# Hybrid gated linear recurrence and dilated attention block with squared-ReLU MLP

A Trainium2 kernel in Tile, and a series of changes to it. Each change is traced through the code, then its result is given.

The kernel computes a layer in which a convolution with a gated linear recurrence and a windowed attention feed one output projection, followed by a squared-ReLU MLP and a final normalisation. Most fp32 products are made from three matmuls on hi and lo parts (as in `mm3`), and the attention half of the output projection and most of the MLP use seven block products in place of eight. The attention runs as five passes `i` of four steps `u`, with other work put in between by `fill` and by the lists in `plan`. TensorE, ScalarE, VectorE and GpSimd keep the order of the code, as does the sync queue inside the attention loop. Work tiles share a few tags, chiefly `g` (25 slots of [128, 512]) and `g8` (2 boxes of eight such planes), and a tile gets its slot at its first write once an earlier holder's last reader is done.

## The inputs

The reference program's inputs, by name, type and shape:

~~~text
x: float32 [1, 512, 1024]
attn_norm_g: float32 [1, 1024]
w_in: float32 [1, 1024, 2560]
conv_w: float32 [1, 4, 512]
conv_b: float32 [1, 512]
lru_wa_fwd: float32 [1, 8, 64, 64]
lru_ba_fwd: float32 [1, 512]
lru_wx_fwd: float32 [1, 8, 64, 64]
lru_bx_fwd: float32 [1, 512]
lru_lam_fwd: float32 [1, 512]
lru_wa_bwd: float32 [1, 8, 64, 64]
lru_ba_bwd: float32 [1, 512]
lru_wx_bwd: float32 [1, 8, 64, 64]
lru_bx_bwd: float32 [1, 512]
lru_lam_bwd: float32 [1, 512]
rel_bias: float32 [32, 8]
norm_rnn_g: float32 [1, 512]
norm_attn_g: float32 [1, 512]
w_out: float32 [1, 1024, 1024]
mlp_norm_g: float32 [1, 1024]
w_up: float32 [1, 1024, 4096]
w_down: float32 [1, 4096, 1024]
final_norm_g: float32 [1024]
~~~

## The kernel

This version passes the check below. Parts that the changes do not touch are left out, as marked.

~~~python
import math
from collections import deque
from contextlib import ExitStack
import numpy as np
import concourse.bass as bass
import concourse.tile as tile
from concourse import mybir
from concourse._compat import with_exitstack
from concourse.masks import make_identity
FT = mybir.dt.float32
FR = mybir.dt.float32r
AF = mybir.ActivationFunctionType
OP = mybir.AluOpType
P = 128
S = 512
D = 1024
KD = D // P
NH = 8
DH = 64
NBUCK = 32
MAXD = 1024
PATTERNS = ((128, 1), (512, 4), (2048, 16))
EPS = 1e-6
LRU_C = 8.0
NEG = -1e30
DFF = 4096
NF = DFF // P
PRE = 6
SC = (20, 21, 22, 23, 24, 25, 26, 27, 40, 41, 43, 45, 47, 49, 51, 53)
HF = NF // 2
NQ = HF // 4
TH = S // 2
NL = 3
WN = 160
NBC = NH * 2 * S // P
NK = TH + WN
OC = (256, 640)
VEC = {}
# ... lines 39 to 44 left out
NVEC = _o
STEPS = (
    "n0 n1 n2 4:11 4:t1 n3 4:t2 4:21 4:22 4:t3 8:11 8:t1 4:t4 8:21 8:t2 8:22 8:t3 12:11 12:t1 8:t4 12:t2 12:22 12:t3 12:21 12:t4",
    "0:11 0:t1 0:21 0:t2 0:22 0:t3 8:11 8:t1 0:t4 8:21 8:t2 8:22 8:t3 12:11 12:t1 8:t4 12:21 12:t2 12:22 12:t3 4:11 4:t1 12:t4 4:t2 4:22 4:t3 4:21 4:t4")
QUADS = ((4, 8, 12), (0, 8, 12, 4))
ON_ACT = {(h, f, k) for h in range(2) for f in QUADS[h] if (h, f) != (0, 4) for k in ("21", "22", "t3", "t4")}
OSEQ = ("11", "s2", "s3", "s4", "21", "s1", "22")
def up_steps(h):
    return [("n", int(s[1:])) if s[0] == "n" else (s.split(":")[1], int(s.split(":")[0])) for s in STEPS[h].split()]
def up_quadrants(w, f):
    a = w[f:f + 4].reshape(2, 2, P, 2, S).transpose(3, 0, 2, 1, 4)
    w[f:f + 4] = a.reshape(4, P, 2 * S).copy()
def bias_layout(rel_bias):
# ... lines 58 to 76 left out
    return np.concatenate([rel_bias[pos].T.reshape(P, NBC), np.tile(logm, NH).reshape(P, NBC)], axis=1)
@with_exitstack
def hybrid_kernel(ctx: ExitStack, tc, xw0, xw, xn, w_in, w_v, w_out, w_up, w_dn, gates, vecs, bias, fg, out):
    nc = tc.nc
    consts = ctx.enter_context(tc.tile_pool(name="consts", bufs=1))
    big = ctx.enter_context(tc.tile_pool(name="big", bufs=1))
    stream = ctx.enter_context(tc.tile_pool(name="stream", bufs=3))
    work = ctx.enter_context(tc.tile_pool(name="work", bufs=1))
    dram = ctx.enter_context(tc.tile_pool(name="dram", bufs=1, space=bass.MemoryType.DRAM))
    psum = ctx.enter_context(tc.tile_pool(name="psum", bufs=1, space=bass.MemoryType.PSUM))
    ctx.enter_context(tc.manual_schedule(engines={nc.tensor.engine, nc.scalar.engine, nc.vector.engine, nc.gpsimd.engine}))
    act = nc.scalar.activation
    stt = nc.vector.scalar_tensor_tensor
    NG = 25
    def g_(name, dt=FT, shape=(P, S)):
        return work.tile(list(shape), dt, name=name, tag="g", bufs=NG)
    def box(name, dt=FT):
        return work.tile([P, 8, S], dt, name=name, tag="g8", bufs=2)
    def twin(name):
        return work.tile([P, 2, S], FT, name=name, tag="g2", bufs=2)
    def small(name, w):
        return work.tile([P, w], FT, name=name, tag="sm%d" % w, bufs=8)
    def ps_(name, tag):
        return psum.tile([P, S], FT, name=name, tag=tag, bufs={"pj": 4, "gs": 2, "et": 2}[tag])
    def f(t):
        return t.bitcast(FT)
    vt = consts.tile([P, NVEC], FT, name="vt")
    def vec(n, i):
        return vt[:, VEC[n] + i:VEC[n] + i + 1]
    epsb = consts.tile([P, 1], FT, name="epsb")
    nc.vector.memset(epsb, EPS)
    ident = consts.tile([P, P], FT, name="ident")
    make_identity(nc, ident)
    mhalf = consts.tile([P, 4], FT, name="mhalf")
    nc.gpsimd.memset(mhalf, -0.5)
    warm = consts.tile([P, 1], FT, name="warm")
    act(warm, epsb, AF.Exp)
# ... lines 114 to 117 left out
    def softplus_consts():
        ts, tt = nc.gpsimd.tensor_scalar, nc.gpsimd.tensor_tensor
        lam = vt[:, VEC["lam"]:VEC["lam"] + 8]
        e8, sp, z, z2, pl = [small(n, 8) for n in ("e8", "sp8", "z8", "z28", "pl8")]
        cneg = consts.tile([P, 8], FT, name="cneg")
        chalf = consts.tile([P, 8], FT, name="chalf")
# ... lines 124 to 174 left out
    C_G, C_V, C_QK, C_WO, C_WA, C_UP = 4, 8, 12, 20, 24, 31
    raws, splits = {}, {}
    st = {"rc": 0}
    def ublock(h, b, f):
        return w_up[h * HF + f + {"11": 0, "12": 1, "21": 2, "22": 3}[b]]
# ... lines 180 to 185 left out
    def oblock(b):
        return w_out[1, int(b[1]) - 1, int(b[0]) - 1]
    def wblock(h, b, q):
        return w_dn[h, int(b[1]) - 1, (int(b[0]) - 1) * NQ + q]
    plain = deque(i for i, c in enumerate(chunks) if c is not None and not (isinstance(c, tuple) and (c[1][0] in "st" or c[0] == "o" and c[1] != "11")))
    def emit_dma():
        if plain:
            i = plain.popleft()
            r = stream.tile([P, 1024], FT, name="wraw", tag="wraw", bufs=3)
# ... lines 195 to 197 left out
    ON_DVE = (4, 7, 8, 9)
# ... lines 199 to 201 left out
    def conv_hi(i):
        if i < len(chunks):
            i = swap.get(i, i)
            hi = stream.tile([P, 1024], FR, name="whi", tag="whi", bufs=4)
# ... lines 206 to 217 left out
    def conv_lo(i):
        if i < len(chunks):
# ... lines 220 to 224 left out
            lo = stream.tile([P, 1024], FR, name="wlo", tag="wlo", bufs=4)
# ... lines 226 to 254 left out
    def feed(c, k):
        if k == 2:
            conv_hi(c + 3)
        elif k == 4:
            conv_lo(c + 3)
    def feed_q(c, k):
        if k == 1:
            conv_hi(c + 3)
        elif k == 5:
            conv_lo(c + 3)
    def mm3(o, a, b, first, last, on=False):
        nc.tensor.matmul(o, lhsT=a[0], rhs=b[0], start=bool(first), stop=False, skip_group_check=on)
        nc.tensor.matmul(o, lhsT=a[0], rhs=b[1], start=False, stop=False, skip_group_check=on)
        nc.tensor.matmul(o, lhsT=a[1], rhs=b[0], start=False, stop=bool(last), skip_group_check=on)
    gwr = {}
    def gate_load(t):
        gwr[t] = g_("gwr", shape=(P, 4 * DH))
        nc.sync.dma_start(gwr[t], gates[t])
    h_hi = big.tile([P, KD, S], FR, name="h_hi", tag="bigA")
    h_lo = big.tile([P, KD, S], FR, name="h_lo", tag="bigB")
    XW, XG = S + 3 * P, S + KD
    ag = consts.tile([P, KD], FT, name="ag")
    xwt, w3, w3b = [], [], []
    for k in range(KD):
        if 4 <= k < 7:
            xwt.append(stream.tile([P, 1024], FT, name="wraw", tag="wraw", bufs=3)[:, :XW])
        else:
            xwt.append(work.tile([P, 1024], FT, name="tw", tag="tw", bufs=4)[:, :XW if k else XG + 3 * P])
# ... lines 283 to 317 left out
    def sq(k):
        sqx[k] = g_("sqx")
        act(sqx[k], xwt[k][:, :S], AF.Square)
    def addsq(k):
        nc.vector.tensor_tensor(sqx[0], sqx[0], sqx.pop(k), op=OP.add)
# ... lines 323 to 337 left out
    def hk(k):
        return (h_hi[:, k, :], h_lo[:, k, :])
    def wk(c, k):
        if c < 3 or (c, k) == (3, 0):
            return tuple(t[:, c * P:(c + 1) * P] for t in w3[k])
        hi, lo = splits[c]
        return (hi[:, k * P:(k + 1) * P], lo[:, k * P:(k + 1) * P])
    def fan(t, c, n, w):
        base = t[:, c:c + 1]
        return bass.AP(tensor=base.tensor, offset=base.offset, ap=[base.ap[0]] + ([[1, n]] if n > 1 else []) + [[0, w]])
    def rows_of(cols, tag):
        pr = ps_("prow", tag)
        for tt in range(4):
            nc.tensor.transpose(pr[:, tt * P:(tt + 1) * P], cols(tt), ident)
        return pr
    def rstd_cols(ssc, n):
        v = small("rv", 4)
        nc.vector.tensor_scalar(v, ssc, 1.0 / n, EPS, op0=OP.mult, op1=OP.add)
        r = consts.tile([P, 4], FT, name="rcol_%d" % st["rc"])
# ... lines 357 to 359 left out
    def row_tile(cols, tag):
        pr = rows_of(lambda tt: fan(cols, tt, 1, P), tag)
        r = g_("rrow")
        act(r, pr, AF.Copy)
        return r
    def turned(ss, tag):
        pc = ps_("pcs", tag)
        for tt in range(4):
            nc.tensor.transpose(pc[:, tt * P:(tt + 1) * P], ss[:, tt * P:(tt + 1) * P], ident)
        return pc
    def row_sums(pc):
        c = small("cs", 4)
        nc.vector.tensor_reduce(c, pc.rearrange("p (t c) -> p t c", t=4), axis=mybir.AxisListType.X, op=OP.add)
        return c
# ... lines 374 to 383 left out
    for k in range(KD):
        if k < 2:
            for i, (a, b) in enumerate(((0, 0), (0, 1), (1, 0))):
                for t in range(3):
                    nc.tensor.matmul(pxr[t], lhsT=wk(t, k)[a], rhs=hk(k)[b], start=i == 0 and k == 0, stop=False)
# ... lines 389 to 395 left out
    bt = consts.tile([P, 2 * NBC], FT, name="bt")
    nbd = dram.tile([NH, 2 * S], FT, name="nbd")
    def bias_prep():
        stt(bt[:, :NBC], bt[:, :NBC], -1.0, bt[:, NBC:], op0=OP.mult, op1=OP.subtract)
        nc.gpsimd.dma_start(bass.AP(tensor=nbd.tensor, offset=nbd.offset, ap=[[NBC, P], [1, NBC]]), bt[:, :NBC])
    tws = {}
    def load_tw(h, v):
        t = work.tile([P, 1024], FT, name="tw", tag="tw", bufs=4)[:, :2 * WN + TH + P]
        b = nbd.offset + h * 2 * S
        nc.sync.dma_start(t[:, WN:WN + TH + P], bass.AP(tensor=nbd.tensor, offset=b, ap=[[1, P], [1, TH + P]]))
        k = TH - WN - v
        nc.sync.dma_start(bass.AP(tensor=t.tensor, offset=t.offset, ap=[t.ap[0], [WN + TH + P, 2], [1, WN]]),
                          bass.AP(tensor=nbd.tensor, offset=b + S + k, ap=[[1, P], [P - 1 + v - k, 2], [1, WN]]))
        tws[h, v] = t
    def by_parity(t):
        return t.rearrange("p (s n) -> p s n", s=2)
    def in_turn(t):
        return t.rearrange("p (n s) -> p s n", s=2)
    halves = (slice(0, 64), slice(64, 128))
    xc, gt, gact = {}, {}, {}
    xrt = {}
    def conv_a(t, pp):
        xr = g_("xr")
        nc.vector.tensor_tensor(in_turn(xr), by_parity(pp), by_parity(rstd), op=OP.mult)
        if t == 0:
            xcb.append(box("xc"))
        c = xcb[0][:, t, :]
        act(c, xr, AF.Identity, scale=vec("w2", t), bias=vec("cb", t))
        xrt[t], xc[t] = xr, c
    def conv_b(t):
        xr, c = xrt.pop(t), xc[t]
        stt(c[:, 2:], xr[:, :S - 2], vec("w0", t), c[:, 2:], op0=OP.mult, op1=OP.add)
        stt(c[:, 1:], xr[:, :S - 1], vec("w1", t), c[:, 1:], op0=OP.mult, op1=OP.add)
# ... lines 429 to 431 left out
    def swapped(o, t):
        for b in range(2):
            nc.sync.dma_start(o[halves[1 - b]], t[halves[b]])
        return o
    PG = ("gs", "et", "gs", "et", "pj", "pj", "pj", "gs", "et", "gs", "et", "pj", "pj", "pj", "pj", "gs")
    def lru_gates():
        tags = iter(PG)
        for t in range(4):
            for j in range(2):
                pg = [ps_("pg", next(tags)) for _ in range(2)]
                for d in range(2):
                    for b in range(2):
                        c = slice((2 * d + j) * DH, (2 * d + j + 1) * DH)
                        nc.tensor.matmul(pg[d][halves[b ^ d]], lhsT=gwr[t][halves[b], c], rhs=xc[t][halves[b]], start=True, stop=True)
                for d in range(2):
                    m = 2 * d + j
                    gact[t, m] = g_("ga")
                    act(gact[t, m], pg[d], AF.Sigmoid, bias=vec(("ba0", "bx0", "ba1", "bx1")[m], t))
    def lru_x(t):
        for m, x in ((1, xc[t]), (3, xcs.pop(t))):
            o = gact[t, m]
            nc.vector.tensor_tensor(o, o, x, op=OP.mult)
        del gwr[t], xc[t]
    lru_a, lab = {}, []
    def lru_exp(t):
        if not lab:
            lab.append(box("la"))
        for d in range(2):
            r = gact[t, 2 * d]
            a = lab[0][:, 2 * t + d, :]
            act(a, r, AF.Exp, scale=cneg[:, d * 4 + t:d * 4 + t + 1])
            act(r, r, AF.Tanh, scale=chalf[:, d * 4 + t:d * 4 + t + 1])
            lru_a[t, d] = a
    def lru_sqrt(t):
        for d in range(2):
            act(gact[t, 2 * d], gact[t, 2 * d], AF.Sqrt)
    def lru_gelu(t):
        act(gt[t], gt[t], AF.Gelu_apprx_tanh)
    def scan_ops(t):
        hs = []
        def one(d):
            def pre():
                r, ix, a = gact[t, 2 * d], gact.pop((t, 2 * d + 1)), lru_a[t, d]
                stt(r, a, 1.0, r, op0=OP.add, op1=OP.mult)
                nc.vector.tensor_tensor(ix, ix, r, op=OP.mult)
                hs.append(ix)
            def run():
                r, ix, a = gact.pop((t, 2 * d)), hs.pop(), lru_a.pop((t, d))
                if d == 0:
                    nc.vector.tensor_tensor_scan(r, a, ix, 0.0, op0=OP.mult, op1=OP.add)
# ... lines 482 to 487 left out
        def pre1():
            keep = hs.pop()
            p1()
            hs.append(keep)
            hs[0], hs[1] = hs[1], hs[0]
        def keep_hs():
            r1()
            hs[1] = swapped(g_("hs"), hs[1])
            scanned[t] = hs
# ... lines 497 to 499 left out
        def both():
            hs, g = scanned.pop(t), gt.pop(t)
            nc.gpsimd.tensor_tensor(hs[0], hs[0], hs[1], op=OP.add)
            nc.gpsimd.tensor_tensor(by_parity(g), by_parity(g), in_turn(hs[0]), op=OP.mult)
            yrnn[t] = g
# ... lines 505 to 508 left out
    def y_sq(y, half):
        t = g_("ysq")
        act(t, y, AF.Square)
        pend.setdefault(half, deque()).append(t)
# ... lines 513 to 518 left out
    def y_hi(k, y):
        ycat[k] = (g_("yh", FR), g_("yl", FR))
        act(ycat[k][0], y, AF.Copy, scale=vec("yg", k))
    def y_lo(k, y):
        hi, lo = ycat[k]
        stt(lo, y, vec("yg", k), f(hi), op0=OP.mult, op1=OP.subtract)
# ... lines 525 to 527 left out
    def rnn_cols():
        rc[0] = rstd_cols(col_sums(ssy[0]), S)
# ... lines 530 to 542 left out
    def gate_evac(t, p):
        g = g_("gt")
        nc.vector.tensor_tensor(g, p, rstd, op=OP.mult)
        gt[t] = g
    def weave(main, sub, first, step):
        for n, th in enumerate(main):
            th()
            if sub and n >= first and (n - first) % step == 0:
                sub.popleft()()
    def xmm(ks):
        for k in ks:
            mm3(pxr[3], wk(3, k), hk(k), False, k == KD - 1)
# ... lines 555 to 585 left out
    def gate_done(t):
        def run(p):
            gate_evac(t, p)
        return run
# ... lines 590 to 622 left out
    vs = big.tile([P, 4, S], FT, name="vs", tag="bigC")
# ... lines 624 to 637 left out
    def q_evac(p, pp):
        t = raw[p, 0] = g_("qraw")
        stt(t[:, ::-1], pp, -(DH ** -0.5), rstd, op0=OP.mult, op1=OP.mult)
    def k_evac(p, pp):
        t = raw[p, 1] = g_("kraw")
        nc.vector.tensor_tensor(t, pp, rstd, op=OP.mult)
    kks = {}
    def s_hi(p, is_k):
        if is_k:
            pool, tag = (work, "kk") if p % 2 else (big, "bigD")
            kks[p] = pool.tile([P, 2, S + TH], FR, name="kk", tag=tag, bufs=1)
# ... lines 649 to 652 left out
    def s_lo(p, is_k):
        x = raw.pop((p, is_k))
        if is_k:
            k = kks[p]
            nc.vector.tensor_tensor(k[:, 1, :S], x, f(k[:, 0, :S]), op=OP.subtract)
            nc.sync.dma_start(f(k[:, :, S:]), f(k[:, :, :TH]))
        else:
            t = qs_[p, 1] = g_("ql", FR)
            nc.vector.tensor_tensor(t, x, f(qs_[p, 0]), op=OP.subtract)
    et, en, zs = {}, {}, {}
    psq = {}
    QT = ((1, 0), (1, 1), (0, 0), (0, 1))
    QSEQ = (0, 3, 1, 2)
    def att_s(p, us):
        for u in us:
            psq[p, u] = [ps_("ps", "pj" if u % 2 else "gs") for _ in range(2)]
        for i, (a, b) in enumerate(((0, 0), (0, 1), (1, 0))):
            for u in us:
                qt = QSEQ[u]
                w = {(0, 0): TH + TH - WN, (0, 1): 0, (1, 0): TH - WN, (1, 1): TH}[QT[qt]]
                for e, r in enumerate(halves):
                    nc.tensor.matmul(psq[p, u][e][:, :NK], lhsT=qs_[p, a][r, P * qt:P * qt + P], rhs=kks[p][r, b, w:w + NK], start=i == 0, stop=i == 2)
    def att_e(p, u):
# ... lines 676 to 693 left out
        if u == 3:
            del qs_[p, 0], qs_[p, 1], kks[p]
    ez = [twin("e") for _ in range(2)]
    nc.gpsimd.memset(ez[0][:, :, :S - NK], 0.0)
    nc.gpsimd.memset(ez[1][:, :, NK:], 0.0)
    POS = (0, 2, 3, 1)
    turn, eb = {}, {}
    def at_(t, off, *dims):
        return bass.AP(tensor=t.tensor, offset=t.offset + off, ap=[list(t.ap[0])] + [list(d) for d in dims])
    def att_d(p, u):
        if u == 0:
            turn[p] = box("turn")
        qt = QSEQ[u]
        nc.vector.transpose(at_(turn[p], P // 4 * POS[qt], [P, 8], [1024, 4], [1, 32]), ez[QT[qt][1]])
    def att_m(p):
        t, b = turn.pop(p), box("ett")
        t, b = [x.rearrange("p (a c) n -> p a (c n)", c=2) for x in (t, b)]
        for i in range(4):
            for j in range(4):
                (nc.gpsimd if 4 * i + j in (3, 6, 9, 12, 15) else nc.sync).dma_start(b[32 * j:32 * j + 32, i, :], t[32 * i:32 * i + 32, j, :])
        eb[p] = b
    def blocks(jt):
        par, hj = jt // 2, jt % 2
        own = [(2 * (1 - par) + a, (P * hj if a else TH + P * hj)) for a in range(2)]
        oth = [(2 * par + a, (TH + P * hj if a else P * hj)) for a in range(2)]
        return (own + oth, slice(0, NK)) if hj else (oth + own, slice(S - NK, S))
    def att_t(h, jt):
        pt = ps_("pt", "et")
        bs = list(enumerate(blocks(jt)[0]))
        bs.pop(3 if jt % 2 else 0)
        for i, (qt, k) in bs:
            nc.tensor.transpose(pt[:, i * P:(i + 1) * P], en[h][qt][:, k:k + P], ident)
        if "t" not in et:
            et["t"] = box("ett")
        t = et[h, jt] = et["t"][:, 4 * (h % 2) + jt, :]
        c = slice(bs[0][0] * P, (bs[2][0] + 1) * P)
# ... lines 730 to 746 left out
    zd = dram.tile([4, 32, P], FT, name="zd")
    def att_z(p):
        rz, zt = [work.tile([P, 32], FT, name=n, tag="zt", bufs=3) for n in ("rz", "zt")]
# ... lines 750 to 752 left out
        nc.vector.transpose(zt, rz)
        nc.sync.dma_start(bass.AP(tensor=zd.tensor, offset=zd.offset + 32 * P * p, ap=[[32, 4], [P, 32], [1, 32]]), zt)
    def att_zd(p):
        zrow[p] = g_("zrow")
        for e in range(2):
            nc.sync.dma_start(zrow[p][halves[e]], bass.AP(tensor=zd.tensor, offset=zd.offset + 32 * P * p + 4 * S * e, ap=[[0, 16], [S, 4], [1, S]]))
    def att_y(p):
        y_add(1)
    at, osum, osp, yat = {}, {}, {}, {}
    tl, tr = slice(0, TH), slice(TH, S)
    def o_tiles(n):
        if n not in osp:
            osp[n] = (g_("oh", FR), g_("ol", FR))
        return osp[n]
    def o_src(n, k):
        return at[k][:, tl] if n == "11" else osum[n, k]
    def o_hi(n, k):
        act(o_tiles(n)[0][:, k * TH:(k + 1) * TH], o_src(n, k), AF.Copy)
    def o_lo(n, k):
        hi, lo = osp[n]
        c = slice(k * TH, (k + 1) * TH)
        nc.vector.tensor_tensor(lo[:, c], o_src(n, k), f(hi)[:, c], op=OP.subtract)
    def o_hi2(k):
        act(o_tiles(k)[0], at[2 + k], AF.Copy)
    def o_lo2(k):
        nc.vector.tensor_tensor(osp[k][1], at[2 + k], f(osp[k][0]), op=OP.subtract)
    osb = {}
    def o_sum(n, k):
        if n not in osb:
            osb[n] = g_("osum")
        o = osum[n, k] = osb[n][:, k * TH:(k + 1) * TH]
        a = at[k]
        if n == "s1":
            nc.vector.tensor_tensor(o, at[k + 2][:, tr], a[:, tr], op=OP.subtract)
        elif n == "s2":
            stt(o, a[:, tl], -1.0, osum["s1", k], op0=OP.mult, op1=OP.subtract)
        elif n == "s3":
            nc.vector.tensor_tensor(o, a[:, tl], a[:, tr], op=OP.subtract)
        else:
            stt(o, osum["s2", k], -1.0, at[k + 2][:, tl], op0=OP.mult, op1=OP.subtract)
    def o_part(w, tt, k):
        if w in ("21", "s4"):
            c = slice((w == "s4") * TH + tt * P, (w == "s4") * TH + (tt + 1) * P)
            return [t[:, c] for t in osp[k]]
        return [t[:, k * TH + tt * P:k * TH + (tt + 1) * P] for t in osp[w]]
    def ev_parts(p, e, jt):
        b, o = eb[p], pav[p][64 * e:64 * e + 64]
        h0 = 1 - jt % 2
        for n, qs in enumerate(((0, 3), (1, 2))):
            c = 512 * e + P * (jt if n == 0 else (jt + 2) % 4) + 64 * n
            d = P * (qs[1] - qs[0])
            if jt not in qs:
                yield at_(b, c, [1024, 4], [1, 64]), at_(o, P * qs[0], [32, 4], [d, 2], [1, 32])
            else:
# ... lines 807 to 810 left out
                yield at_(b, c + 1024 * a1 + 32 * k, [1024, 3], [1, 32]), at_(o, P * qs[k] + 32 * a1, [1, 96])
    def att_av(p, jts):
        if 0 in jts:
            pav[p] = ps_("pav", "gs" if p == 3 else "et")
        if p < 3:
            for jt in jts:
                for i, parts in enumerate(zip(ev_parts(p, 0, jt), ev_parts(p, 1, jt))):
                    for e, (x, o) in enumerate(parts):
                        h = 2 * p + e
                        nc.tensor.matmul(o, lhsT=vs[:, jt, h * DH:(h + 1) * DH], rhs=x,
                                         start=jt == 0 and i == 0, stop=jt == 3 and i == 2, skip_group_check=True)
            del eb[p]
        for jt in jts if p == 3 else ():
            parts = av_parts(jt)
            for i, (ci, co) in enumerate(parts):
                for e in range(2):
                    a = slice(64 * e, 64 * e + 64)
                    h = 2 * p + e
                    nc.tensor.matmul(pav[p][a, co], lhsT=vs[:, jt, h * DH:(h + 1) * DH], rhs=et[h, jt][:, ci],
                                     start=jt == 0 and i == 0, stop=jt == 3 and i == len(parts) - 1, skip_group_check=True)
            for e in range(2):
                del et[2 * p + e, jt]
        if 3 in jts:
            y = g_("yp")
            nc.vector.tensor_tensor(y[:, ::-1], pav.pop(p), zrow.pop(p), op=OP.mult)
            yat[p] = y
            if p == 3:
                att_a(p)
            if p != 2:
                att_q(p)
            if p < 2:
                att_a(p)
    def att_q(p):
        y_sq(yat[p], 1)
    def att_a(p):
        at[p] = g_("at")
        act(at[p], yat[p], AF.Copy, scale=vec("yg", 4 + p))
# ... lines 848 to 864 left out
        def end(n, tt):
            stt(x1[tt, n], pw[n, tt], rc[0][:, tt:tt + 1], x1[tt, n], op0=OP.mult, op1=OP.add)
# ... lines 867 to 887 left out
    KSPLIT = {7: s_hi, 8: s_lo}
# ... lines 889 to 895 left out
    def fill(n):
        for _ in range(n):
            if fillers and fillers[0] is None:
                fillers.popleft()
                load_x()
            if fillers:
                fillers.popleft()()
# ... lines 903 to 907 left out
    def add_x():
        for fn in more.popleft() if more else ():
            fn()
    def load_x():
        xb = big.tile([P, KD, S], FT, name="x1", tag="bigA")
        ws = big.tile([P, 4, 1024], FT, name="ws", tag="bigB")
        b12, b22, b21, s1 = [ws[:, i, :] for i in range(4)]
        tt = nc.vector.tensor_tensor
        def chunk(n, t):
            raws[C_WA + OSEQ.index(n)] = t
        def x_in(g, n):
            x1[g, n] = xb[:, 2 * g + n, :]
            return lambda: nc.sync.dma_start(x1[g, n], xn[2 * g + n])
        def w_in(t, b):
            return lambda: nc.sync.dma_start(t, oblock(b))
        def sum1():
            tt(s1, b12, raws[C_WA], op=OP.add)
        def sum2():
            t = work.tile([P, 1024], FT, name="tw", tag="tw", bufs=4)
            tt(t, s1, b22, op=OP.add)
            chunk("s2", t)
            t4 = work.tile([P, 1024], FT, name="tw", tag="tw", bufs=4)
            chunk("s4", t4)
            more[1].append(lambda: tt(t4, t, b21, op=OP.add))
        def sum3():
            tt(b12, b12, b22, op=OP.add)
# ... lines 934 to 946 left out
    def rnn_end(t):
        last[t]()
    def rnn_sq(t):
        y_sq(yrnn[t], 0)
    def hi(t):
        return lambda: y_hi(t, yrnn[t])
    def lo(t):
        return lambda: y_lo(t, yrnn.pop(t))
    def end(t):
        return lambda: rnn_end(t)
    def sq_(t):
        return lambda: rnn_sq(t)
    def add():
        y_add(0)
    def op(fn, *a):
        return lambda: fn(*a)
# ... lines 963 to 970 left out
    for i in range(3):
        for key, (is_k, fn) in {(0, 2): (0, s_hi), (1, 0): (0, s_lo), (2, 2): (1, s_hi), (3, 0): (1, s_lo)}.items():
            plan.setdefault((i,) + key, []).append(lambda fn=fn, a=(i + 1, is_k): fn(*a))
    def beside(*key):
        for e in plan.pop(key, ()):
            e()
    for n in range(PRE):
        if n == 0:
            s_hi(0, 1)
            s_lo(0, 1)
        fill(1)
    assert not scans
    for key, fs in (((4, 0, 2), [(att_a, 2), (o_sum, "s1", 0), (o_sum, "s2", 0), (o_sum, "s3", 0)]),
                    ((4, 1, 0), [(o_sum, "s3", 1), (o_sum, "22", 0)]), ((4, 1, 2), [(o_hi, "s2", 0), (o_hi, "11", 0)]),
                    ((4, 2, 0), [(o_lo, "s2", 0), (o_lo, "11", 0)]), ((4, 2, 2), [(att_q, 2), (o_hi, "11", 1), (o_hi, "s3", 0), (o_hi, "s3", 1)]),
                    ((4, 3, 0), [(o_lo, "11", 1), (o_lo, "s3", 0)]),
                    ((4, 3, 4), [(att_y, 2), (o_lo, "s3", 1), (o_hi2, 0), (o_hi, "s1", 0), (o_hi, "22", 0)])):
        plan[key] = [op(*a) for a in fs]
    FILL = {(3, 0): (1, 1, 1, 0), (3, 1): (1, 1, 1, 0), (3, 2): (1, 1, 1, 0), (4, 0): (0, 1, 0, 0), (4, 1): (0, 1, 0, 1), (4, 2): (0, 1, 0, 0), (4, 3): (0, 1, 0, 0)}
    AVS = {(1, 2): (0,), (2, 2): (1,), (3, 2): (2,)}
    with tc.manual_schedule(engines={nc.sync.engine}):
        for i in range(5):
            for u in range(4):
                if i < 4:
                    if u % 2 == 0:
                        att_s(i, (u, u + 1))
                    for p in AVS.get((i, u), ()):
                        att_av(p, range(4))
                    if u == 2 and i < 3 or u == 0 and i:
                        for e in range(2):
                            load_tw(2 * (i + u // 2) + e, u // 2)
                if i == 4:
                    att_t(2 * i - 2, u)
                    att_t(2 * i - 1, u)
# ... lines 1005 to 1011 left out
                beside(i, u, 0)
                fill(FILL.get((i, u), (1, 1, 1, 1))[0])
                beside(i, u, 1)
                fill(FILL.get((i, u), (1, 1, 1, 1))[1])
                if u == 1 and i >= 1:
                    att_zd(i - 1)
                for p in AVS.get((i, u), ()):
                    if p != 2:
                        att_y(p)
                beside(i, u, 2)
                fill(FILL.get((i, u), (1, 1, 1, 1))[2])
                beside(i, u, 3)
                fill(FILL.get((i, u), (1, 1, 1, 1))[3])
                if i < 3 and u:
                    for v in {1: (0, 1), 2: (2,), 3: (3,)}[u]:
                        att_d(i, v)
                    if u == 3:
                        att_m(i)
                add_x()
                beside(i, u, 4)
    assert not plan and not more
    def load_t(half, n, f0):
        t = work.tile([P, 1024], FT, name="tw", tag="tw", bufs=4)
        nc.sync.dma_start(t, ublock(half, "12", f0))
        for b in {"t1": ("11",), "t2": ("11", "22"), "t3": ()}[n]:
            nc.gpsimd.dma_start(t, ublock(half, b, f0), accum_op=OP.add)
        raws[cq[half, f0, n]] = t
    hb, hm, po = {}, {}, {}
    OEND = {"11": (0, 0), "21": (0, 0), "s1": (1, 1), "22": (0, 1), "s2": (0, 1), "s3": (1, 1), "s4": (1, 0)}
    def wo_m(w, tt, k):
        b, tag = {"21": ("c", "pj"), "s1": ("b", "pj"), "22": ("b", "pj")}.get(w, ("a", "et"))
        new = w in ("11", "21", "s1")
        if new and tt == 0 and k == 0:
            po[b] = [ps_("pwo", tag) for _ in range(2)]
        hi, lo = splits[C_WA + OSEQ.index(w)]
        sl = slice(k * S, (k + 1) * S)
        mm3(po[b][tt], o_part(w, tt, k), (hi[:, sl], lo[k] if isinstance(lo, list) else lo[:, sl]), k == 0 and new, k == 1, True)
    def wo_x(w, tt):
        b = {"21": "c", "s1": "b", "22": "b"}.get(w, "a")
        i, n = OEND[w]
        g = 2 * i + tt
        if w in ("s4", "21", "s1", "22"):
            if n == 0 and tt == 0:
                st["x1n"] = twin("x1n")
            if w == "s1" and tt == 0:
                st["x1k"] = work.tile([P, 3, S], FT, name="x1n", tag="kk", bufs=1)
            x1n[g, n] = st["x1n"][:, tt, :] if n == 0 else g_("x1n") if g == 1 else st["x1k"][:, g and g - 1, :]
        stt(x1n.get((g, n), x1[g, n]), po[b][tt], (nrc if n else rc[1])[:, g:g + 1], x1[g, n], op0=OP.mult, op1=OP.add)
    def h2_t(k, tag):
        if not hb:
            hb["h"] = big.tile([P, KD, S], FR, name="h2h", tag="bigB")
            hb["l"] = [t[:, j, :] for c in ("bigC", "bigD") for t in (big.tile([P, KD // 2, S], FR, name="h2l", tag=c),) for j in range(KD // 2)]
        pt = ps_("pxt", tag)
        n, j = k // 4, k % 4
        for tt in range(4):
            nc.tensor.transpose(pt[:, tt * P:(tt + 1) * P], x1n[tt, n][:, j * P:(j + 1) * P], ident)
        act(hb["h"][:, k, :], pt, AF.Copy, scale=vec("mg", k))
        hm[k] = g_("hm")
        act(hm[k], pt, AF.Copy, scale=vec("mg", k))
    def h2_l(k):
        nc.vector.tensor_tensor(hb["l"][k], hm[k], f(hb["h"])[:, k, :], op=OP.subtract)
    fill(1)
    conv_lo(C_WA + 2)
    att_av(3, range(4))
    fill(1)
    o_sum("s1", 1)
    o_sum("s2", 1)
    o_hi("s2", 1)
    remake(C_WA + OSEQ.index("s4"))
    fill(1)
    att_y(3)
    rc[1] = rstd_cols(col_sums(ssy[1]), S)
    fill(4)
    remake(C_WA + OSEQ.index("21"))
    fill(len(fillers))
    nrc = consts.tile([P, 4], FT, name="nrc")
    nc.vector.tensor_scalar(nrc, rc[1], -1.0, None, op0=OP.mult)
    def cv(j):
        return {0: lambda: conv_hi(C_WA + j), 3: lambda: conv_lo(C_WA + j)}
    BES = {w: cv(i + 3) for i, w in enumerate(OSEQ)}
    BES["11"].update({1: lambda: (o_lo("s2", 1), o_hi2(1), remake(C_WA + OSEQ.index("s1"))), 3: lambda: (st["wo"](2), o_lo2(0))})
    BES["s2"].update({1: lambda: conv_lo(C_WA + 3), 2: lambda: o_hi("s1", 1), 3: lambda: (conv_lo(C_WA + 4), o_lo2(1))})
    BES["s3"][3] = lambda: (conv_lo(C_WA + 5), st["wo"](3))
    BES["s4"].update({1: lambda: (o_lo("s1", 0), o_sum("22", 1)), 2: lambda: o_hi("22", 1)})
    BES["21"].update({1: lambda: o_lo("s1", 1), 3: lambda: conv_lo(C_WA + 7)})
    BES["s1"].update({1: lambda: (o_lo("22", 0), o_lo("22", 1), h2_t(0, "gs")), 2: lambda: h2_t(1, "gs"), 3: lambda: (conv_lo(C_WA + 8), h2_l(0))})
    BES["22"].update({1: lambda: (h2_t(2, "gs"), h2_l(1)), 2: lambda: (h2_t(3, "gs"), conv_lo(C_WA + 9)), 3: lambda: (h2_l(2), h2_l(3))})
    for w in OSEQ:
        for i in range(4):
# ... lines 1101 to 1104 left out
            if i in BES[w]:
                BES[w][i]()
        if w in ("s3", "s4", "21"):
            load_t(0, {"s3": "t1", "s4": "t2", "21": "t3"}[w], 4)
    h2h, h2l = hb["h"], hb["l"]
    ssn = {}
    r2 = {}
    def x1_sq(tt, n):
        s = small("ssn", 1)
        scr = g_("scr")
        act(scr, x1n[tt, n], AF.Square, accum_out=s)
        ssn[tt, n] = s
        if n == 1:
            r = consts.tile([P, 1], FT, name="r2_%d" % tt)
            nc.vector.tensor_tensor(r, ssn[tt, 0], s, op=OP.add)
            nc.vector.tensor_scalar(r, r, 1.0 / D, EPS, op0=OP.mult, op1=OP.add)
            nc.vector.reciprocal(r, r)
            r2[tt] = r
    rb, opa, opsplit, opdone, opb = {}, {}, {}, set(), []
    def h2k(k):
        return (h2h[:, k, :], h2l[k])
    def up_pair(q):
        p = q % (HF // 4)
        if q < HF // 4 or not all((x, t) in rb_done for x in (p, q) for t in range(2)):
            if q >= HF // 4 or not all((p + HF // 4, t) in rb_done for t in range(2)):
                return
            q = p + HF // 4
        if not opb:
            opb.append(box("as"))
        for n, m in enumerate(("s1", "s2", "s3", "22")):
            opa[m, p] = opb[0][:, 4 * n + p, :] if n < 2 else g_("as")
        a11, a21, a12, a22 = rb[p, 0], rb.pop((p, 1)), rb[q, 0], rb[q, 1]
        e, s2, s3, s4 = [opa[n, p] for n in ("s1", "s2", "s3", "22")]
        def end():
            stt(s4, s2, -1.0, a12, op0=OP.mult, op1=OP.subtract)
            opdone.add(p)
        opq.append(lambda: nc.vector.tensor_tensor(e, a22, a21, op=OP.subtract))
        opq.append(lambda: stt(s2, a11, -1.0, e, op0=OP.mult, op1=OP.subtract))
        opq.append(lambda: nc.vector.tensor_tensor(s3, a11, a21, op=OP.subtract))
        opq.append(end)
    opq = deque()
    def op_next():
        if opq:
            opq.popleft()()
    rb_done = set()
    def up_evac(ff, p):
        q, c = ff // 2, slice((ff % 2) * TH, (ff % 2 + 1) * TH)
        for t in range(2):
            if (q, t) not in rb:
                rb[q, t] = g_("a")
            act(rb[q, t][:, c], p[:, t * TH:(t + 1) * TH], AF.Relu)
        if ff % 2:
            for t in range(2):
                nc.vector.tensor_tensor(rb[q, t], rb[q, t], rb[q, t], op=OP.mult)
                rb_done.add((q, t))
            up_pair(q)
    SUMS = ("t1", "t2", "t3", "22")
    hsd = [dram.tile([P, 1024], FT, name="hsd%d" % i) for i in range(4)]
    hsum, hsp = {}, {}
    left, right = slice(0, TH), slice(TH, S)
    def h_sums(k):
# ... lines 1166 to 1169 left out
        a, b = hm.pop(k), hm.pop(k + 4)
        e, s2, s3, s4 = [hsum[n, m][:, c] for n in SUMS]
        nc.vector.tensor_tensor(e, b[:, right], a[:, right], op=OP.subtract)
        stt(s2, a[:, left], -1.0, e, op0=OP.mult, op1=OP.subtract)
        nc.vector.tensor_tensor(s3, a[:, left], a[:, right], op=OP.subtract)
        stt(s4, b[:, left], -1.0, s2, op0=OP.mult, op1=OP.subtract)
        if k % 2:
            for i, n in enumerate(SUMS):
                nc.sync.dma_start(hsd[i][:, m * S:(m + 1) * S], hsum[n, m])
    HSEQ = [(n, m) for n in ("t1", "t2", "22", "t3") for m in range(2)]
    HJ = 20
    FGP = ((0, 32, 64, 128), (0, 32, 64, 96, 128))
    def h_load(i):
        n, m = HSEQ[i]
        if i == 6:
            st["hs"] = big.tile([P, 2, S], FT, name="hs", tag="bigA")
        hsum[n, m] = st["hs"][:, i - 6, :] if i >= 6 else g_("hs")
        nc.sync.dma_start(hsum[n, m], hsd[SUMS.index(n)][:, m * S:(m + 1) * S])
    def h_hi(n, m):
        i = HSEQ.index((n, m))
        if i == 0:
            st["hl"] = box("hl", FR)
        hsp[n, m] = (g_("hh", FR), st["hl"][:, i, :])
        act(hsp[n, m][0], hsum[n, m], AF.Copy)
    def h_lo(n, m):
        nc.vector.tensor_tensor(hsp[n, m][1], hsum.pop((n, m)), f(hsp[n, m][0]), op=OP.subtract)
    def h_part(kind, k):
        if kind in SUMS:
            c = slice((k % 2) * TH, (k % 2 + 1) * TH)
            return [x[:, c] for x in hsp[kind, k // 2]]
        k, c = {"11": (k, left), "21": (k + 4, left), "t4": (k + 4, right)}[kind]
        return [h2h[:, k, c], h2l[k][:, c]]
    pend_sq = deque()
    def quad_evac(kind, f0, bank, keep, on_act):
        q = f0 // 2
        a, b, c = bank["a"], bank.get("b"), bank.get("c")
        if kind in ("11", "t1", "t2"):
            keep[kind] = g_("v")
            act(keep[kind], c if kind == "t1" else a, AF.Copy)
            return
        key = {"t3": (q + 1, 1), "21": (q, 0), "t4": (q, 1), "22": (q + 1, 0)}.get(kind)
        if key is None:
            return
        r = rb[key] = g_("a")
        if kind == "t4":
            act(r, a, AF.Relu)
        else:
            x, y = {"t3": (keep.get("t1"), a), "21": (keep.get("11"), b), "22": (keep.get("t2"), c)}[kind]
            nc.vector.tensor_tensor(r, x, y, op=OP.add)
        def squared():
# ... lines 1220 to 1226 left out
            else:
                stt(r, r, 0.0, r, op0=OP.max if kind == "21" else OP.min, op1=OP.mult)
            rb_done.add(key)
            if (key[0], 1 - key[1]) in rb_done:
                up_pair(key[0])
        if on_act:
            pend_sq.append((st["step"] - (kind == "t4"), squared))
        else:
            squared()
    def a_parts(w, q):
        return {"11": lambda: rb[q, 0], "21": lambda: rb[q + HF // 4, 0], "s4": lambda: rb[q + HF // 4, 1]}.get(w, lambda: opa[w, q])()
    def a_hi(w, q):
        if w == "s1":
            t = work.tile([P, 1024], FR, name="tw", tag="tw", bufs=4)
            hi, lo = t[:, :S], t[:, S:]
        else:
            hi, lo = g_("ah", FR), g_("al", FR)
        act(hi, a_parts(w, q), AF.Copy)
        opsplit[w, q] = (hi, lo)
    def a_lo(w, q):
        hi, lo = opsplit[w, q]
        nc.vector.tensor_tensor(lo, a_parts(w, q), f(hi), op=OP.subtract)
        if w in ("s1", "s2", "s3", "22"):
            del opa[w, q]
        elif w == "11":
            del rb[q, 0]
        elif w == "21":
            del rb[q + HF // 4, 0]
# ... lines 1255 to 1257 left out
    def fin_half(tt, n):
        s = small("sso", 1)
        scr = g_("scr")
        act(scr, x1n[tt, n], AF.Square, accum_out=s)
        sso[tt, n] = s
    rfs = {}
    def fin_r(tt):
        r = rfs[tt] = small("rf", 1)
        nc.vector.tensor_tensor(r, sso[tt, 0], sso[tt, 1], op=OP.add)
        act(r, r, AF.Sqrt, scale=1.0 / D, bias=epsb)
    def out_rows(tt):
        return out.rearrange("(n s) d -> s n d", s=2)[tt // 2, (tt % 2) * P:(tt % 2 + 1) * P]
# ... lines 1270 to 1286 left out
    def fin_right(tt, p, b):
# ... lines 1288 to 1294 left out
        o = work.tile([P, D], FT, name="tw", tag="tw", bufs=4)
# ... lines 1296 to 1298 left out
        for a, b in ((0, OC[0]), OC):
            nc.vector.tensor_scalar(o[:, a:b], t[:, a:b], r, None, op0=OP.mult)
            nc.sync.dma_start(rows[:, a:b], o[:, a:b])
    def fin_other(tt):
        fin_half(tt, 1)
        if tt == 3:
            act(sso[3, 1], sso[3, 1], AF.Identity, scale=1.0 / D, bias=epsb)
        if tt == 3:
            t = work.tile([P, D], FT, name="tw", tag="tw", bufs=4)
            xf[tt, "all"], xf[tt, 0], xf[tt] = t, t[:, :S], t[:, S:]
        else:
            xf[tt] = g_("xf")
        nc.vector.tensor_tensor(xf[tt], x1n[tt, 1], fgt[1], op=OP.mult)
    def load_s1(half, ts, qs=range(NQ)):
        for q in qs:
            t = ts[:, q, :]
            nc.sync.dma_start(t, wblock(half, "11", q))
            nc.gpsimd.dma_start(t, wblock(half, "12", q), accum_op=OP.add)
            raws[cd_[half] + 2 * q + 1] = t
    def load_s3(half, q):
        t = work.tile([P, 1024], FT, name="tw", tag="tw", bufs=4)
        nc.sync.dma_start(t, wblock(half, "12", q))
        nc.gpsimd.dma_start(t, wblock(half, "22", q), accum_op=OP.add)
        raws[cd_[half] + 4 * NQ + 2 * q] = t
    ts = None
    nr2 = {}
    for half in range(2):
        c0, cd = cu.get((half, 0)), cd_[half]
        rb_done.clear()
        opdone.clear()
        opb.clear()
        seq = chunks[cd:cd + 7 * NQ]
        todo = deque((w, q) for _, w, q in seq)
        start = 0
        if half == 0:
            start = 3
            pu = [ps_("pu", "pj") for _ in range(start)]
            for k in range(KD):
# ... lines 1337 to 1358 left out
        def scale_neg():
            nonlocal ts
            ts = big.tile([P, NQ, 1024], FT, name="ts", tag="bigA")
            for tt in range(4):
                nr2[tt] = consts.tile([P, 1], FT, name="nr2_%d" % tt)
                nc.vector.tensor_scalar(nr2[tt], r2[tt], -1.0, None, op0=OP.mult)
        def next_a():
            if todo and todo[0][1] in ready:
                a_hi(*todo[0])
                a_lo(*todo.popleft())
# ... lines 1369 to 1405 left out
            def run():
                h_hi(n, m)
                h_lo(n, m)
            return run
        def xt(tt, n):
            return lambda: x1_sq(tt, n)
        def load_1(q):
            def run():
                nonlocal ts
                if half == 1 and q == 0:
                    ts = big.tile([P, NQ, 1024], FT, name="ts", tag="bigA")
# ... lines 1417 to 1445 left out
        def add(src, i, tt, n):
            g = 2 * i + tt
            stt(x1n[g, n], src, (nr2 if n == 1 else r2)[g], x1n[g, n], op0=OP.mult, op1=OP.add)
# ... lines 1449 to 1549 left out
def kernel(**inputs):
# ... lines 1551 to 1555 left out
    def cols(v):
        return v.reshape(-1, P).T
# ... lines 1558 to 1575 left out
    def other(v):
        return v.reshape(4, 2, DH)[:, ::-1].reshape(-1)
# ... lines 1578 to 1590 left out
    for n, arr in arrs.items():
        feed["in_%s_dram" % n] = arr
        args.append(nc.dram_tensor("in_%s_dram" % n, arr.shape, mybir.dt.from_np(arr.dtype),
                                   kind="ExternalInput").ap())
    args.append(nc.dram_tensor("out_0_dram", (S, D), FT, kind="ExternalOutput").ap())
# ... lines 1596 to 1600 left out
~~~

## The check

Each version is built for the chip and then run in the instruction-level simulator with its race detector on. The run must end, and the outputs must be finite and agree with the reference within bounds. A version can fail by a data race (a PSUM bank conflict among them), a semaphore race, a deadlock, NaN or inf, wrong values, a read of memory that it has not written, or a refusal by the build. The simulator fills memory that was never written with NaN and refuses most reads of bytes that still belong to an earlier tile. Tile gives a tile its slot at its first write; tiles of one tag take their slots in the order in which the code first writes them, while other ready work may be reordered; a deadlock over slots is found when the kernel is built.

## Change 1, to the kernel above

~~~diff
--- before.py
+++ after.py
@@ -710,7 +710,7 @@
         t, b = [x.rearrange("p (a c) n -> p a (c n)", c=2) for x in (t, b)]
         for i in range(4):
             for j in range(4):
-                (nc.gpsimd if 4 * i + j in (3, 6, 9, 12, 15) else nc.sync).dma_start(b[32 * j:32 * j + 32, i, :], t[32 * i:32 * i + 32, j, :])
+                nc.sync.dma_start(b[32 * j:32 * j + 32, i, :], t[32 * i:32 * i + 32, j, :])
         eb[p] = b
     def blocks(jt):
         par, hj = jt // 2, jt % 2
@@ -980,10 +980,9 @@
             s_lo(0, 1)
         fill(1)
     assert not scans
-    for key, fs in (((4, 0, 2), [(att_a, 2), (o_sum, "s1", 0), (o_sum, "s2", 0), (o_sum, "s3", 0)]),
-                    ((4, 1, 0), [(o_sum, "s3", 1), (o_sum, "22", 0)]), ((4, 1, 2), [(o_hi, "s2", 0), (o_hi, "11", 0)]),
-                    ((4, 2, 0), [(o_lo, "s2", 0), (o_lo, "11", 0)]), ((4, 2, 2), [(att_q, 2), (o_hi, "11", 1), (o_hi, "s3", 0), (o_hi, "s3", 1)]),
-                    ((4, 3, 0), [(o_lo, "11", 1), (o_lo, "s3", 0)]),
+    for key, fs in (((4, 1, 2), [(att_a, 2), (o_sum, "s1", 0), (o_sum, "s2", 0), (o_sum, "s3", 0), (o_sum, "s3", 1), (o_sum, "22", 0)]),
+                    ((4, 2, 0), [(o_hi, "s2", 0), (o_hi, "11", 0)]), ((4, 2, 2), [(o_lo, "s2", 0), (o_lo, "11", 0)]),
+                    ((4, 3, 0), [(att_q, 2), (o_hi, "11", 1), (o_hi, "s3", 0), (o_hi, "s3", 1)]), ((4, 3, 2), [(o_lo, "11", 1), (o_lo, "s3", 0)]),
                     ((4, 3, 4), [(att_y, 2), (o_lo, "s3", 1), (o_hi2, 0), (o_hi, "s1", 0), (o_hi, "22", 0)])):
         plan[key] = [op(*a) for a in fs]
     FILL = {(3, 0): (1, 1, 1, 0), (3, 1): (1, 1, 1, 0), (3, 2): (1, 1, 1, 0), (4, 0): (0, 1, 0, 0), (4, 1): (0, 1, 0, 1), (4, 2): (0, 1, 0, 0), (4, 3): (0, 1, 0, 0)}
@@ -992,10 +991,10 @@
         for i in range(5):
             for u in range(4):
                 if i < 4:
+                    for p in AVS.get((i, u), ()):
+                        att_av(p, range(4))
                     if u % 2 == 0:
                         att_s(i, (u, u + 1))
-                    for p in AVS.get((i, u), ()):
-                        att_av(p, range(4))
                     if u == 2 and i < 3 or u == 0 and i:
                         for e in range(2):
                             load_tw(2 * (i + u // 2) + e, u // 2)
@@ -1022,9 +1021,8 @@
                 fill(FILL.get((i, u), (1, 1, 1, 1))[2])
                 beside(i, u, 3)
                 fill(FILL.get((i, u), (1, 1, 1, 1))[3])
-                if i < 3 and u:
-                    for v in {1: (0, 1), 2: (2,), 3: (3,)}[u]:
-                        att_d(i, v)
+                if i < 3:
+                    att_d(i, u)
                     if u == 3:
                         att_m(i)
                 add_x()
@@ -1130,9 +1128,9 @@
                 return
             q = p + HF // 4
         if not opb:
-            opb.append(box("as"))
+            opb.extend([box("as"), box("as")])
         for n, m in enumerate(("s1", "s2", "s3", "22")):
-            opa[m, p] = opb[0][:, 4 * n + p, :] if n < 2 else g_("as")
+            opa[m, p] = opb[n // 2][:, 4 * (n % 2) + p, :]
         a11, a21, a12, a22 = rb[p, 0], rb.pop((p, 1)), rb[q, 0], rb[q, 1]
         e, s2, s3, s4 = [opa[n, p] for n in ("s1", "s2", "s3", "22")]
         def end():
@@ -1186,10 +1184,7 @@
         hsum[n, m] = st["hs"][:, i - 6, :] if i >= 6 else g_("hs")
         nc.sync.dma_start(hsum[n, m], hsd[SUMS.index(n)][:, m * S:(m + 1) * S])
     def h_hi(n, m):
-        i = HSEQ.index((n, m))
-        if i == 0:
-            st["hl"] = box("hl", FR)
-        hsp[n, m] = (g_("hh", FR), st["hl"][:, i, :])
+        hsp[n, m] = (g_("hh", FR), g_("hl", FR))
         act(hsp[n, m][0], hsum[n, m], AF.Copy)
     def h_lo(n, m):
         nc.vector.tensor_tensor(hsp[n, m][1], hsum.pop((n, m)), f(hsp[n, m][0]), op=OP.subtract)
~~~

All att_m copies go to nc.sync, several attention steps move, opa lies in two as boxes instead of one plus g tiles, and each hl becomes a g tile. Two things are to be checked: whether both g8 slots can be free when each half first writes its as boxes, and whether the 25 g slots cover the hh and hl tiles beside rb and hsum.

`if not opb` makes both boxes at a half's first `up_pair` that finds its partner done. The box `et["t"]` was last read by `att_av(3, range(4))`, and `hl` is no longer a box. In the first half `up_pair` needs `rb` of q and q + 4, which do not exist before 8:t3. Both `g8` slots are free there.

In `g`, `HSEQ` has 8 entries, so hh and hl are 16 tiles, all written by 4:t3 and read again in quadrant 12. `g_("x1n")` adds 1. n0 to n3 leave 4 `rb` tiles, 4:21, 4:22 and 4:t3 add 3, and 8:11 adds a `v`: 16 + 1 + 4 + 3 + 1 = 25. Next, 8:t1 runs `act(keep[kind], c if kind == "t1" else a, AF.Copy)` into a 26th.

The `v` leaves at 8:21, which writes a later `g` tile. The `rb` tiles wait for partners from quadrants 8 and 12, also later `g` tiles. The 16 wait for products behind 8:t3 on TensorE. 8:t3 adds into running sum `a` only after 8:t2's copy, again a later `g` tile. `fin_half` still has to read the `x1n` tile. No slot returns.

Verdict: it deadlocks.

Result: the version deadlocked.

~~~text
DeadlockException: Deadlock detected!
Tile hs_3784 (needed by I-3785, InstDMACopy from kernel.py::1185) is waiting for a slot of tag 'bigA' of pool 'big' (bufs=1); all of that tag's slots are held by ts_2742.
Tile v_2683 (needed by I-2684, InstActivation from kernel.py::1203) is waiting for a slot of tag 'g' of pool 'work' (bufs=25); all of that tag's slots are held by a_2308, a_2310, a_2322, a_2324, a_2534, a_2576, a_2610, hh_2275, hh_2300, hh_2330, hh_2353, hh_2372, hh_2405, hh_2421, hh_2450, hl_2276, hl_2301, hl_2331, hl_2354, hl_2373, hl_2406, hl_2422, hl_2451, v_2649, x1n_2136.
Tile wraw_2705 (needed by I-2706, InstDMACopy from kernel.py::195) is waiting for a slot of tag 'wraw' (without tag= or offset=, a tile's tag is its name) of pool 'stream' (bufs=3); all of that tag's slots are held by wraw_2442, wraw_2558, wraw_2672.
[cut]
~~~

## Change 2, to the kernel above

~~~diff
--- before.py
+++ after.py
@@ -980,10 +980,9 @@
             s_lo(0, 1)
         fill(1)
     assert not scans
-    for key, fs in (((4, 0, 2), [(att_a, 2), (o_sum, "s1", 0), (o_sum, "s2", 0), (o_sum, "s3", 0)]),
-                    ((4, 1, 0), [(o_sum, "s3", 1), (o_sum, "22", 0)]), ((4, 1, 2), [(o_hi, "s2", 0), (o_hi, "11", 0)]),
-                    ((4, 2, 0), [(o_lo, "s2", 0), (o_lo, "11", 0)]), ((4, 2, 2), [(att_q, 2), (o_hi, "11", 1), (o_hi, "s3", 0), (o_hi, "s3", 1)]),
-                    ((4, 3, 0), [(o_lo, "11", 1), (o_lo, "s3", 0)]),
+    for key, fs in (((4, 1, 2), [(att_a, 2), (o_sum, "s1", 0), (o_sum, "s2", 0), (o_sum, "s3", 0), (o_sum, "s3", 1), (o_sum, "22", 0)]),
+                    ((4, 2, 0), [(o_hi, "s2", 0), (o_hi, "11", 0)]), ((4, 2, 2), [(o_lo, "s2", 0), (o_lo, "11", 0)]),
+                    ((4, 3, 0), [(att_q, 2), (o_hi, "11", 1), (o_hi, "s3", 0), (o_hi, "s3", 1)]), ((4, 3, 2), [(o_lo, "11", 1), (o_lo, "s3", 0)]),
                     ((4, 3, 4), [(att_y, 2), (o_lo, "s3", 1), (o_hi2, 0), (o_hi, "s1", 0), (o_hi, "22", 0)])):
         plan[key] = [op(*a) for a in fs]
     FILL = {(3, 0): (1, 1, 1, 0), (3, 1): (1, 1, 1, 0), (3, 2): (1, 1, 1, 0), (4, 0): (0, 1, 0, 0), (4, 1): (0, 1, 0, 1), (4, 2): (0, 1, 0, 0), (4, 3): (0, 1, 0, 0)}
@@ -1022,9 +1021,8 @@
                 fill(FILL.get((i, u), (1, 1, 1, 1))[2])
                 beside(i, u, 3)
                 fill(FILL.get((i, u), (1, 1, 1, 1))[3])
-                if i < 3 and u:
-                    for v in {1: (0, 1), 2: (2,), 3: (3,)}[u]:
-                        att_d(i, v)
+                if i < 3:
+                    att_d(i, u)
                     if u == 3:
                         att_m(i)
                 add_x()
~~~

The att_a, att_q, o_sum, o_hi and o_lo steps move later in the fifth pass, and att_d runs once per u, starting at u = 0. Two things are to be checked: whether the turn box can take a g8 slot at each pass's first att_d, and whether every moved step still follows its producers, precedes its consumers and finds g slots.

`assert not scans` stands before the loop, so the readers of `xc` and `la` are issued before `turn[0]` is written at (0, 0). For i = 1 and 2 the two `g8` slots hold `turn[i-1]` and `eb[i-1]`. The last readers of `turn[i-1]` are the 16 copies of `att_m`, issued at (i-1, 3). For i = 2 they need the slot that `att_av(0)` returns at (1, 2). Every wait points to earlier work. Over u, `ez` is indexed 0, 1, 1, 0, so `ez[0]` stays whole until u = 3.

`yat[2]` dates from (3, 2). At (4, 1, 2) the list runs `att_a`, "s1", "s2", "s3", "22", each after its inputs. Each `o_hi` comes before its `o_lo`, and `(att_q, 2)` at (4, 3, 0) before `(att_y, 2)` at (4, 3, 4). `beside` visits 0 to 4 in every step, and `wo_m` follows the loop.

Of `yat[2]`, `at[0]`, `at[2]` and the sum, split and square tiles, 7, 9, 10 and 11 are live after (4, 1, 2), (4, 2, 0), (4, 2, 2) and (4, 3, 0), where the kernel above holds 9, 10, 11 and 12. The `g` slots suffice.

Verdict: it passes the check.

Result: the version passed the check.

## Change 3, on top of change 2

~~~diff
--- before.py
+++ after.py
@@ -710,7 +710,7 @@
         t, b = [x.rearrange("p (a c) n -> p a (c n)", c=2) for x in (t, b)]
         for i in range(4):
             for j in range(4):
-                (nc.gpsimd if 4 * i + j in (3, 6, 9, 12, 15) else nc.sync).dma_start(b[32 * j:32 * j + 32, i, :], t[32 * i:32 * i + 32, j, :])
+                nc.sync.dma_start(b[32 * j:32 * j + 32, i, :], t[32 * i:32 * i + 32, j, :])
         eb[p] = b
     def blocks(jt):
         par, hj = jt // 2, jt % 2
@@ -762,7 +762,10 @@
     tl, tr = slice(0, TH), slice(TH, S)
     def o_tiles(n):
         if n not in osp:
-            osp[n] = (g_("oh", FR), g_("ol", FR))
+            if not osp:
+                st["o"] = box("o", FR)
+            i = ("s2", "11", "s3", "s1", "22", 0, 1).index(n)
+            osp[n] = tuple(st["o"][:, 2 * i + j, :] for j in range(2)) if i < 4 else (g_("oh", FR), g_("ol", FR))
         return osp[n]
     def o_src(n, k):
         return at[k][:, tl] if n == "11" else osum[n, k]
@@ -991,10 +994,10 @@
         for i in range(5):
             for u in range(4):
                 if i < 4:
+                    for p in AVS.get((i, u), ()):
+                        att_av(p, range(4))
                     if u % 2 == 0:
                         att_s(i, (u, u + 1))
-                    for p in AVS.get((i, u), ()):
-                        att_av(p, range(4))
                     if u == 2 and i < 3 or u == 0 and i:
                         for e in range(2):
                             load_tw(2 * (i + u // 2) + e, u // 2)
@@ -1021,8 +1024,9 @@
                 fill(FILL.get((i, u), (1, 1, 1, 1))[2])
                 beside(i, u, 3)
                 fill(FILL.get((i, u), (1, 1, 1, 1))[3])
-                if i < 3:
-                    att_d(i, u)
+                if i < 3 and u:
+                    for v in {1: (0, 1), 2: (2,), 3: (3,)}[u]:
+                        att_d(i, v)
                     if u == 3:
                         att_m(i)
                 add_x()
~~~

Four oh/ol pairs move from g into one o box, all att_m copies go to nc.sync, att_av precedes att_s, and att_d for u = 0 again waits until u = 1. Two things are to be checked: whether the o box has a g8 slot beside the ett and later boxes, and whether att_av placed before att_s waits only on work already issued.

`o_tiles` is first called for "s2" at (4, 2, 0), and i < 4 gives planes `2 * i + j` from 0 to 7, all eight. `turn[2]` ended with the copies of `att_m(2)`, `eb[2]` with `att_av` at (3, 2), and `et["t"]` has held one slot since (4, 0). The second is for `o`. `et["t"]` ends with `att_av(3, range(4))`, `o` with the "s1" products, sixth in `OSEQ`. The box `hl` needs `hm` of k + 4, hence right halves of `x1n` that "22", the seventh, first writes; `as` comes later still. Both find a slot.

`AVS` runs `att_av(p)` at (p + 1, 2). Its `eb[p]` copies stand at (p, 3), its `zrow[p]` at (p + 1, 1). `att_s` issues only matmuls, into "gs" and "pj" banks, while `pav` takes "et", so the swap reorders TensorE alone. On sync the copies wait for the transposes and for `eb[p-1]`, read one step earlier. The products wait for each copy's full count, which the Trainium skill (DMA: Bandwidth & Descriptors) requires.

With `ez` indexed 0, 1, 1, 0, both transposes at u = 1 precede the overwrites at u = 2 and 3.

Verdict: it passes the check.

Result: the version passed the check.
